# A change to a kernel

A Trainium2 kernel in Tile. Each change is traced through the code before it is run; then its result is given, and at the end why.

## The inputs

From the reference program:

~~~python
D_MODEL = 1024
BATCH = 1
SEQ = 256
DEPTH = 2
D_FF = 2752
HEAD_DIM = 64
HEAD_SLOTS = 16
NUM_BUCKETS = 32
T5_MAX_EXACT = 16
T5_MAX_DIST = 128
Q_BLOCK = 128
GATHER_Q_BLOCK = 32
RMS_EPS = 1e-6
NEG_INF = -1e30
MLA_HEADS = 8
MLA_NOPE = 64
MLA_ROPE = 32
MLA_V = 64
MLA_Q_LORA = 256
MLA_KV_LORA = 128
ROPE_THETA = 10000.0
NSA_HEADS = 8
NSA_GROUPS = 2
NSA_HPG = NSA_HEADS // NSA_GROUPS
NSA_CMP_LEN = 32
NSA_CMP_STRIDE = 16
NSA_CMP_HID = 256
NSA_SLC_BLOCK = 64
NSA_SLC_TOP = 8
NSA_WINDOW = 512
NSA_FORCED = 1e6
DIL_PAIRS = ((128, 1), (512, 4), (2048, 16))
DIL_HPG = 4
DIL_SLOTS = len(DIL_PAIRS) * DIL_HPG
MOBA_HEADS = 4
MOBA_BLOCK = 256
MOBA_TOP = 3
EV_SPLITS = (MLA_Q_LORA, MLA_KV_LORA, MLA_ROPE, NSA_HEADS * HEAD_DIM) + (NSA_GROUPS * HEAD_DIM,) * 6 + (3 * NSA_HEADS,)
EV_COLS = sum(EV_SPLITS)
EV_OUT = MLA_HEADS * MLA_V + NSA_HEADS * HEAD_DIM
OD_SPLITS = (DIL_SLOTS * HEAD_DIM,) * 3 + (MOBA_HEADS * HEAD_DIM,) * 3
OD_COLS = sum(OD_SPLITS)
def setup_inputs(seed: int = 0) -> dict:
    key = jax.random.key(seed)
    keys = iter(jax.random.split(key, 32))
    def nrm(shape, scale):
        return jax.random.normal(next(keys), shape, jnp.float32) * scale
    return {
        'x': nrm((BATCH, SEQ, D_MODEL), 1.0),
        'c': nrm((BATCH, D_MODEL), 1.0),
        't5_bias': nrm((NUM_BUCKETS, HEAD_SLOTS), 0.5),
        'ada_w': nrm((DEPTH, D_MODEL, 9 * D_MODEL), D_MODEL ** -0.5),
        'ada_b': nrm((DEPTH, 9 * D_MODEL), 0.02),
        'norm_g': 1.0 + nrm((DEPTH, 3, D_MODEL), 0.05),
        'ffn_w_in': nrm((DEPTH, 2, D_MODEL, 2 * D_FF), D_MODEL ** -0.5),
        'ffn_w_out': nrm((DEPTH, 2, D_FF, D_MODEL), D_FF ** -0.5),
        'ev_w_in': nrm((N_EVEN, D_MODEL, EV_COLS), D_MODEL ** -0.5),
        'ev_w_out': nrm((N_EVEN, EV_OUT, D_MODEL), EV_OUT ** -0.5),
        'mla_q_norm_g': 1.0 + nrm((N_EVEN, MLA_Q_LORA), 0.05),
        'mla_kv_norm_g': 1.0 + nrm((N_EVEN, MLA_KV_LORA), 0.05),
        'mla_w_uq': nrm((N_EVEN, MLA_Q_LORA, MLA_HEADS * (MLA_NOPE + MLA_ROPE)), MLA_Q_LORA ** -0.5),
        'mla_w_ukv': nrm((N_EVEN, MLA_KV_LORA, MLA_HEADS * (MLA_NOPE + MLA_V)), MLA_KV_LORA ** -0.5),
        'mla_qk_g': 1.0 + nrm((N_EVEN, 2, MLA_NOPE + MLA_ROPE), 0.05),
        'nsa_cmp_pe': nrm((N_EVEN, 2, NSA_CMP_LEN, HEAD_DIM), 0.1),
        'nsa_cmp_w1': nrm((N_EVEN, 2, NSA_CMP_LEN * HEAD_DIM, NSA_CMP_HID), (NSA_CMP_LEN * HEAD_DIM) ** -0.5),
        'nsa_cmp_w2': nrm((N_EVEN, 2, NSA_CMP_HID, HEAD_DIM), NSA_CMP_HID ** -0.5),
        'nsa_qk_g': 1.0 + nrm((N_EVEN, 2, HEAD_DIM), 0.05),
        'od_w_in': nrm((N_ODD, D_MODEL, OD_COLS), D_MODEL ** -0.5),
        'od_w_out': nrm((N_ODD, OD_OUT, D_MODEL), OD_OUT ** -0.5),
        'dil_qk_g': 1.0 + nrm((N_ODD, 2, HEAD_DIM), 0.05),
        'moba_qk_g': 1.0 + nrm((N_ODD, 2, HEAD_DIM), 0.05),
    }
def setup_inputs(seed=0):
    import zlib
    import numpy as np
    out = dict(_drawn_inputs(seed))
    spreads = {}
    factors = {'mla_q_norm_g': 8.0,
     'mla_kv_norm_g': 4.141,
     'mla_qk_g': 8.0,
     'nsa_cmp_pe': 4.83,
     'nsa_qk_g': 8.0,
     'dil_qk_g': 8.0,
     'moba_qk_g': 8.0}
    for name, (base, spread) in spreads.items():
        noise = np.random.default_rng([zlib.crc32(name.encode()), seed]).standard_normal(out[name].shape)
        drawn = base * np.exp(spread * noise) if base else spread * noise
        out[name] = jnp.asarray(drawn.astype(out[name].dtype))
    for name, factor in factors.items():
        out[name] = (out[name] * factor).astype(out[name].dtype)
    return out
~~~

## The kernel

This version passes the check below. Parts that the changes do not touch are left out, as marked.

~~~python
import math
from contextlib import ExitStack
import numpy as np
import concourse.bass as bass
import concourse.tile as tile
from concourse import mybir
from concourse._compat import with_exitstack
F32 = mybir.dt.float32
I32 = mybir.dt.int32
F32R = mybir.dt.float32r
AF = mybir.ActivationFunctionType
OP = mybir.AluOpType
AX = mybir.AxisListType
S = 256
# ... lines 15 to 36 left out
):
    nc = tc.nc
    V, A, G, T = nc.vector, nc.scalar, nc.gpsimd, nc.tensor
# ... lines 40 to 42 left out
    slots = ctx.enter_context(tc.tile_pool(name="slots", bufs=NS))
    hl = ctx.enter_context(tc.tile_pool(name="hl", bufs=HLN))
    keep = ctx.enter_context(tc.tile_pool(name="keep", bufs=1))
    small = ctx.enter_context(tc.tile_pool(name="small", bufs=4))
    psum = ctx.enter_context(tc.tile_pool(name="psum", bufs=4, space=bass.MemoryType.PSUM))
    dram = ctx.enter_context(tc.tile_pool(name="dram", bufs=1, space=bass.MemoryType.DRAM))
    ctx.enter_context(tc.manual_schedule())
    def acc():
        return psum.tile([128, 512], F32, tag="acc", name="acc")
    def wps():
        return psum.tile([128, 512], F32, tag="w", name="wps")
    jobs, tiles, done_flags = [], {}, []
# ... lines 55 to 61 left out
    live = []
    def pump():
        while nxt[0] < len(jobs):
# ... lines 65 to 74 left out
            t = slots.tile([128, SLOT], F32, name="slot")
# ... lines 76 to 102 left out
    def settle():
        while owed:
# ... lines 105 to 121 left out
        h = pool.tile([128, width], F32R, tag="H", name="H")
# ... lines 123 to 136 left out
    def piece(i):
        settle()
        while len(ready) <= i:
# ... lines 140 to 142 left out
    def pop(n=1, ahead=True):
# ... lines 144 to 146 left out
        while ahead and prep():
# ... lines 148 to 192 left out
                  (h == 1 or u == 10) and kk + 2 == nk)
    def o_piece(f, u, ft):
        rows = 64 if (u, ft) == (10, 1) else 128
        add_piece(("o", f, u), lambda t: t[0:rows, 1024 * ft:1024 * ft + 1024], ident_dst, rows, 1024, ft == 1)
    def ffn_stream(f, ada, first=None):
        ada = list(ada)
        n = len(ada)
        share = [0, 1, 3, 5, 7, 8, 8] if first else [n * c // 5 for c in range(6)] + [n]
        phase[0] = f
        for c in range(6):
            for kh in range(4 if c < 5 else 2):
                if c == 0 and kh == 2 and first:
                    first()
                ab_job(f, c, kh)
            if c:
                o_job(f, 2 * c - 1)
            o_job(f, 2 * c)
            if f == 0 and c == 2:
                add_job("bias", lambda: write_bias())
            for a in ada[share[c]:share[c + 1]]:
                ada_job(*a)
        for u in range(11):
            if u == 0 and first:
                for uu in range(2):
                    for kp in range(2):
                        u_piece(f, uu, kp)
                for uu in range(2):
                    for kp in range(2, 4):
                        u_piece(f, uu, kp)
            elif not (u == 1 and first):
                for kp in range(4):
                    u_piece(f, u, kp)
            if 0 < u < 9:
                for ft in range(2):
                    o_piece(f, u - 1, ft)
        for u in range(8, 11):
            for ft in range(2):
                o_piece(f, u, ft)
    def norm_ada(n):
        i, b = divmod(n, 3)
        return [(i, 6 * b + s) for s in (0, 2, 1, 3)]
    def gate_ada(n):
        i, b = divmod(n, 3)
        return [(i, 6 * b + s) for s in (4, 5)]
# ... lines 237 to 243 stand in the diff
    EVA = ((0, 2), (1, 0), (1, 2))
    EVC = (((0, 0, 416), (416, 928, 384)), ((0, 416, 512), (512, 1312, 408)))
    ev_ada = [(*a, (jh,)) for a in plan_ada["ev"] for jh in range(2)]
    for h in range(2):
        m = (800, 920)[h]
        phase[0] = ("ev", -1)[h]
        for kh in range(4):
            add_job(("evi", h, kh), [(
                lambda t, m=m, d=d, n=n: t[:, 0:2 * m].rearrange("p (k c) -> p k c", k=2)[:, :, d:d + n],
                AP(ev_w_in, kh * 256 * 1720 + c, [[1720, 128], [128 * 1720, 2], [1, n]])) for d, c, n in EVC[h]])
            for k in range(2):
                add_piece(("evi", h, kh), lambda t, k=k, m=m: t[:, m * k:m * k + m], ident_dst, 128, m, k == 1)
            if (h, kh) in EVA:
                ada_job(*ev_ada.pop(0))
    add_job(("uq",), [
        (lambda t: t[:, 0:1536].rearrange("p (k c) -> p k c", k=2),
         AP(mla_w_uq, 0, [[768, 128], [128 * 768, 2], [1, 768]]))])
    add_job(("ukv",), [(lambda t: t[:, 0:1024], AP(mla_w_ukv, 0, [[1024, 128], [1, 1024]]))])
    for kv in range(2):
        for z in range(2):
            add_job(("w1", kv, z), [(
                lambda t: t[:, 0:2048].rearrange("p (k c) -> p k c", k=8),
                AP(nsa_cmp_w1, kv * 2048 * 256 + z * 1024 * 256, [[256, 128], [128 * 256, 8], [1, 256]]))])
    for a in ev_ada:
        ada_job(*a)
    for j in range(4):
        add_job(("evo", j), [(
            lambda t: t[:, 0:2048].rearrange("p (k c) -> p k c", k=2),
            AP(ev_w_out, 256 * j * D, [[D, 128], [128 * D, 2], [1, D]]))] if j < 2 else [(
                lambda t, g=g: t[64 * g:64 * g + 64, 0:2048].rearrange("p (k c) -> p k c", k=2),
                AP(ev_w_out, (512 + 256 * g + 128 * (j - 2)) * D, [[D, 64], [64 * D, 2], [1, D]])) for g in range(2)])
        for k in range(2):
            add_piece(("evo", j), lambda t, k=k: t[:, 1024 * k:1024 * k + 1024], ident_dst, 128, 1024, k == 1)
    ffn_stream(1, plan_ada["f1"])
    ffn_stream(2, plan_ada["f2"])
    od_ada = list(plan_ada["od"])
    for q in range(6):
        phase[0] = "od" if q < 2 else -1
        for kh in range(2):
            add_job(("odi", q, kh), [(
                lambda t: t[:, 0:2048].rearrange("p (k c) -> p k c", k=4),
                AP(od_w_in, kh * 512 * 3072 + (0, 1, 2, 4, 5, 3)[q] * 512, [[3072, 128], [128 * 3072, 4], [1, 512]]))])
            if q in (1, 3) and kh == 0:
                ada_job(*od_ada.pop(0))
            for k in range(2):
                add_piece(("odi", q, kh), lambda t, k=k: t[:, 1024 * k:1024 * k + 1024], ident_dst, 128, 1024, k == 1)
    for a in od_ada:
        ada_job(*a)
# ... lines 292 to 297 left out
    ffn_stream(3, plan_ada["f3"])
# ... lines 299 to 369 left out
    def half_mean(v, m):
        V.tensor_scalar(v, v, 0.5 / m, 0.5 * EPS, op0=OP.mult, op1=OP.add)
    modS, modG, gates = {}, {}, {}
    def ada_steps(i, s, factor, eng):
        b, q = divmod(s, 6)
        n = 3 * i + b
        st = []
        first = n == 0 and q in (0, 2)
        def begin():
            st.append(small.tile([128, 512], F32, tag="ada", name="ada", bufs=3))
            if q >= 4:
                G.memset(st[0], 0.0)
                G.dma_start(st[0][0:1, :], AP(ada_b, i * 9 * D + s * 512, [[512, 1], [1, 512]]))
        def part(jh, js):
            if not st:
                begin()
            w = take(("ada", i, s, jh))[:, 0:2048].rearrange("p (j c) -> p j c", j=4)
            c4 = cact[:, 4 * jh:4 * jh + 4]
            a = st[0]
            if eng is V:
                for j in js:
                    if first and j == 3:
                        if jh == 0:
                            st.append(acc())
                        for c in range(4):
                            T.matmul(st[1][:, c:c + 1], lhsT=w[:, 3, 128 * c:128 * c + 128], rhs=c4[:, 3:4],
                                     start=jh == 0 and c == 0, stop=False, skip_group_check=True)
                    elif jh == 0 and j == 0 and q < 4:
                        V.tensor_scalar(a, w[:, j], c4[:, j:j + 1], None, op0=OP.mult)
                    else:
                        V.scalar_tensor_tensor(a, w[:, j], c4[:, j:j + 1], a, op0=OP.mult, op1=OP.add)
            else:
                G.tensor_tensor(w, w, c4[:, :, None].to_broadcast([128, 4, 512]), op=OP.mult)
                G.tensor_tensor(w[:, 0:2], w[:, 0:2], w[:, 2:4], op=OP.add)
                if jh == 0 and q < 4:
                    G.tensor_tensor(a, w[:, 0], w[:, 1], op=OP.add)
                else:
                    G.tensor_tensor(w[:, 0], w[:, 0], w[:, 1], op=OP.add)
                    G.tensor_tensor(a, a, w[:, 0], op=OP.add)
            if js[-1] == 3:
                done(("ada", i, s, jh))
        def finA():
            if q >= 4:
                st.extend(keep.tile([128, 512], F32R, tag="ytmp", name="ahl", bufs=2) for _ in range(2))
                A.activation(st[1], st[0], AF.Copy)
                owed.append(lambda: V.tensor_tensor(st[2], st[0], st[1].bitcast(F32), op=OP.subtract))
        def finB():
            settle()
            ps = st[1] if first else (acc if n == 0 and q < 4 else wps)()
            if q >= 4:
                if q == 4:
                    gates[n] = keep.tile([128, D], F32, tag="gate", name="gate", bufs=1)
                for z in range(2):
                    T.matmul(ps, lhsT=onesr, rhs=st[1 + z], start=z == 0, stop=z == 1)
                A.activation(gates[n][:, (q - 4) * 512:(q - 3) * 512], ps, AF.Copy, scale=factor)
                return
            for c in range(4):
                T.matmul(ps[:, c:c + 1], lhsT=st[0][:, 128 * c:128 * c + 128], rhs=ones,
                         start=c == 0 and not first, stop=c == 3, skip_group_check=True)
            bcol = vec[i][:, 4 * s:4 * s + 4]
            c0 = 4 * (q % 2)
            if q < 2:
                if n not in modS:
                    modS[n] = const.tile([128, 8], F32, name=f"modS{n}")
                V.tensor_tensor(modS[n][:, c0:c0 + 4], ps[:, 0:4], bcol, op=OP.add)
            else:
                if n not in modG:
                    modG[n] = const.tile([128, 8], F32, name=f"modG{n}")
                o = modG[n][:, c0:c0 + 4]
                V.scalar_tensor_tensor(o, ps[:, 0:4], 1.0, bcol, op0=OP.add, op1=OP.add)
                V.tensor_tensor(o, o, vec[2][:, 8 * n + c0:8 * n + c0 + 4], op=OP.mult)
        cut = ((0, 1), (2, 3)) if eng is V else ((0, 1, 2, 3),)
        return begin, [(("ada", i, s, jh), lambda jh=jh, js=js: part(jh, js)) for jh in range(2) for js in cut], finA, finB
    bgq, fins, tick = [], [], [0]
    TRE, TRF, TRO = 3, 4, 4
    SPL = (1, 0, 0)
    LB = nc.sync, nc.sync, nc.sync
    OF = (7, 8, 9, 10)
    TTJ = 5
    PRE = 1
    OG, FG, RG = 3, 4, 1
    C0, NT = 1, 3
# ... lines 452 to 457 stand in the diff
    def bg_fill(lst, eng=V):
        steps = [(3 * i + s // 6, ada_steps(i, s, 1.0 if (3 * i + s // 6) % 3 == 1 else 0.5, eng)) for i, s in lst]
        for z, (_, (_, parts, fa, fb)) in enumerate(steps):
            nb_ = steps[z + 1][1][0] if z + 1 < len(steps) and lst[z + 1][1] % 6 >= 4 else None
            def last(p=parts[-1][1], fa=fa, fb=fb, nb_=nb_, fbt=FBG if lst[z][1] % 6 >= 4 else FB):
                p()
                if nb_:
                    nb_()
                fins.append((tick[0] + 2, fa))
                fins.append((tick[0] + fbt, fb))
            for nm, p in parts[:-1]:
                bgq.append((index[nm], p))
            bgq.append((index[parts[-1][0]], last))
        if steps and lst[0][1] % 6 >= 4:
            steps[0][1][0]()
    def due(force=False):
        while fins and (force or fins[0][0] <= tick[0]):
            fins.pop(0)[1]()
    def bg(n=2):
        tick[0] += 1
        due()
        lim = index[pieces[npre[0]][0]] if npre[0] < len(pieces) else len(jobs)
        while bgq and n > 0 and bgq[0][0] < min(lim, nxt[0]):
            n -= 1
            bgq.pop(0)[1]()
    def bg_next():
        if len(fins) > 1:
            due(True)
        bgq.pop(0)[1]()
    def bg_flush():
        while bgq:
            bg_next()
        due(True)
    def xtile():
        return keep.tile([128, 1152], F32, tag="xn", name="xn", bufs=3)
    def norm_scale(t, v):
        r = small.tile([128, 1], F32, tag="nr", name="nr")
        rsqrt(r, v, 1)
        xn = xtile()[:, 0:D]
        V.tensor_scalar(xn, xs[t], r, None, op0=OP.mult)
        return xn
    def norm_turn(two, bank):
        pss = []
        for t, q, xn in two:
            pss.append(bank())
            for k in range(4):
                T.transpose(pss[-1][:, 128 * k:128 * k + 128], xn[:, (4 * q + k) * 128:(4 * q + k + 1) * 128], ident)
        return pss
    def norm_T(n, two, y, pss):
        yH, yL = y
        yts = []
        for z, ((t, q, _), ps) in enumerate(zip(two, pss)):
            yt = keep.tile([128, 4, 128], F32, tag="ytmp", name="ytmp", bufs=2)
            for k in range(4):
                kk = 4 * q + k
                src = ps[:, 128 * k:128 * k + 128]
                g, sh = modG[n][:, kk:kk + 1], modS[n][:, kk:kk + 1]
                if z == 0:
                    V.tensor_scalar(yt[:, k], src, g, sh, op0=OP.mult, op1=OP.add)
                else:
                    A.activation(yt[:, k], src, AF.Identity, bias=sh, scale=g)
            yts.append(yt)
        for yt, (t, q, _) in zip(yts, two):
            qs, tsl = slice(4 * q, 4 * q + 4), slice(128 * t, 128 * t + 128)
# ... lines 522 to 547 left out
    class Block:
# ... lines 549 to 561 left out
        def tr(self, t, bank=wps):
# ... lines 563 to 567 left out
            norm_T(self.n + 1, two, self.y, norm_turn(two, bank))
# ... lines 569 to 585 left out
    def ffn(f, blk, ada, begin=None):
        n = (0, 2, 3, 5)[f]
        if not begin:
            bg_fill(ada)
        with (es0 if f == 0 else ExitStack()) as es:
# ... lines 591 to 594 left out
            if not begin:
                more()
            fp = fp0 if f == 0 else es.enter_context(tc.tile_pool(name=f"ffn{f}", bufs=2))
            st = {}
            o = None
            def mmU(ab, t, kp, m, h, l):
                yH, yL = blk.y
                for kk in range(2):
                    k = 2 * kp + kk
                    tsl = slice(128 * t, 128 * t + 128)
                    sl = slice(kk * 2 * m, (kk + 1) * 2 * m)
                    mm3(ab[:, 0:2 * m], yH[:, t, k], yL[:, t, k], h[:, sl], l[:, sl], k == 0, k == 7)
            def silu(u, ab, m, ts=(0, 1)):
                for t in ts:
                    s = fp.tile([128, 256], F32, tag="s", name="s", bufs=2)
                    A.activation(s[:, 0:m], ab[t][:, 0:m], AF.Silu)
                    gt = fp.tile([128, 256], F32, tag="g", name="g", bufs=4)
                    V.tensor_tensor(gt[:, 0:m], s[:, 0:m], ab[t][:, m:2 * m], op=OP.mult)
                    st[u, t] = gt
            def TT(u, ts, bank=wps):
                m = 256 if u < 10 else 192
                if ts[0] == 0:
                    st[u, "T"] = fp.tile([128, 2, 2, S], F32R, tag="gT", name="gT", bufs=3)
                gT = st[u, "T"]
                ps = bank()
                for ft in range(2):
                    mm = min(128, m - 128 * ft)
                    for t in ts:
                        T.transpose(ps[0:mm, 256 * ft + 128 * t:256 * ft + 128 * t + 128],
                                    st[u, t][:, 128 * ft:128 * ft + mm], ident)
                tsl = slice(128 * ts[0], 128 * ts[-1] + 128)
                if m == 256:
                    split_evac((gT[:, 0, :, tsl], gT[:, 1, :, tsl]),
                               ps.rearrange("p (f c) -> p f c", f=2)[:, :, tsl])
                else:
                    for ft, mm in ((0, 128), (1, 64)):
                        split_evac((gT[0:mm, 0, ft, tsl], gT[0:mm, 1, ft, tsl]),
                                   ps[0:mm, 256 * ft + 128 * ts[0]:256 * ft + 128 * ts[-1] + 128])
            def O(u, t, ft, h, l, qs=(0, 1)):
                mm = 64 if (u, ft) == (10, 1) else 128
                gT = st[u, "T"]
                tsl = slice(128 * t, 128 * t + 128)
                for q in qs:
                    sl = slice(512 * q, 512 * q + 512)
                    mm3(o[t][q], gT[0:mm, 0, ft, tsl], gT[0:mm, 1, ft, tsl], h[0:mm, sl], l[0:mm, sl],
                        u == 0 and ft == 0, u == 10 and ft == 1)
            def step():
                pop()
                bg(1)
            if begin:
                abs_ = begin(mmU)
                bg_fill(ada)
                for u in range(2):
                    silu(u, abs_[u], 256)
                late_setup()
            else:
                abs_ = [[wps(), wps()] for _ in range(2)]
                blk.res(1, AHF)
                for j in range(HLN + XN):
                    mmU(abs_[j // 4][0], 0, j % 4, 256, *piece(j))
                    if j == TRF:
                        piece(HLN + XN - 1)
                        blk.tr(1, acc)
                silu(0, abs_[0], 256, (0,))
                for j in range(HLN + XN):
                    mmU(abs_[j // 4][1], 1, j % 4, 256, *piece(0))
                    pop()
                    if j == 3:
                        silu(0, abs_[0], 256, (1,))
                    if j == TTJ:
                        TT(0, (0, 1), acc)
                for j in range(HLN + XN, 8):
                    for t in range(2):
                        mmU(abs_[1][t], t, j % 4, 256, *piece(0))
                    step()
                silu(1, abs_[1], 256)
            o = [[acc(), acc()] for _ in range(2)]
            if begin:
                TT(0, (0, 1))
            for ft in range(2):
                for t in range(2):
                    O(0, t, ft, *piece(0))
                step()
            for u in range(2, 11):
                m = 256 if u < 10 else 192
                ab = [wps(), wps()]
                for kp in range(4):
                    for t in range(2):
                        mmU(ab[t], t, kp, m, *piece(0))
                    if kp == 0:
                        TT(u - 1, (0, 1))
                    step()
                silu(u, ab, m)
                if u == 10:
                    bg_flush()
                    break
                if begin and u == 8:
                    setup_cm.__exit__(None, None, None)
                    more()
# ... lines 694 to 726 left out
    def attention(ap, units, stile, lag, fill=lambda i: None):
        n = len(units)
        nbmax = max(len(u["br"]) for u in units)
        st = {}
        def s0(i):
            u = units[i]
            st[i] = []
            for qT, kT, _, _ in u["br"]:
                ps = wps()
                T.matmul(ps[:, 0:128], lhsT=qT[:, 0:128], rhs=kT[:, 0:128], start=True, stop=True)
                T.matmul(ps[:, 128:384], lhsT=qT[:, 128:256], rhs=kT[:, 0:256], start=True, stop=True)
                st[i].append(ps)
        def logits(i):
# ... lines 740 to 742 left out
            for b, (_, _, M, _) in enumerate(u["br"]):
                ps = st[i][b]
# ... lines 745 to 752 left out
            st[i] = (s, nm)
        def exps(i):
            s, nm = st[i]
# ... lines 756 to 760 left out
            st[i] = (s, den)
        def scale(i):
            u = units[i]
            nb = len(u["br"])
            p, den = st[i]
# ... lines 766 to 778 left out
        def turns(i):
            p, _ = st[i]
            pss = []
            for b in range(len(units[i]["br"])):
                ps = acc()
# ... lines 784 to 786 left out
            st[i] = pss
        def out_of(i):
            pt = ap.tile([128, nbmax, 384], F32, tag="PT", name="PT", bufs=2)
            for b, ps in enumerate(st[i]):
# ... lines 791 to 794 left out
            st[i] = pt
        def s3(i):
            pair = [(units[j], st.pop(j), j % 2) for j in (i - 1, i)]
            o = acc()
            first = True
            if "extra" in units[i]:
                units[i]["extra"](o)
                first = False
            for b in range(nbmax):
                for z in range(2):
                    for u, pt, hp in pair:
# ... lines 806 to 809 left out
                        T.matmul(o[64 * hp:64 * hp + 64, 128 * z:256], lhsT=v[z], rhs=pt[:, b, 256 * z:256 + 128 * z],
                                 start=first and b == 0 and z == 0, stop=b == nb - 1 and z == 1,
                                 skip_group_check=True)
            st["o"] = (units[i]["dst"], o)
        def s4():
            if "o" in st:
                d, o = st.pop("o")
# ... lines 817 to 842 left out
    def out_proj(oT, nj, n):
        o = [[acc(), acc()] for _ in range(2)]
# ... lines 845 to 852 left out
            for t in range(2):
                mm(t, j, *piece(0))
            pop()
        for t in range(2):
            for j in range(HLN - 1):
                split[0] = G if t and j < OG else V
                mm(t, nj - HLN + j, *piece(0 if t else j))
                if t:
                    pop()
            for q in range(2):
                mm(t, nj - 1, *piece(0 if t else HLN - 1), qr=(q,))
            split[0] = V
            if t:
                blk.tr(0)
                pop()
            else:
                blk.res(0)
        return blk
    def load_bias(dst, b0, eng):
        for a in range(0, 128, NCOPY):
            eng.dma_start(dst[a:a + NCOPY], AP(scr, b0 * NCOPY * 384 + 127 - a,
                                             [[383, NCOPY], [NCOPY * 384, dst.shape[1]], [1, 256]]))
    def even(blk, ada):
        bg_fill(ada)
        pa = [[acc(), acc()] for _ in range(2)]
        pb = []
        def mm(a, h, t, k, ph, pl):
            yH, yL = blk.y
            tsl = slice(128 * t, 128 * t + 128)
            for z, (d, _, n) in enumerate(EVC[h]):
                mm3(a[t][z][:, 0:n], yH[:, t, k], yL[:, t, k], ph[:, d:d + n], pl[:, d:d + n], k == 0, k == 7)
        def proj1(k0, k1):
            for k in range(k0, k1):
                for t in range(2):
                    mm(pb, 1, t, k, *piece(0))
                pop()
                bg(PB[k])
        with tc.tile_pool(name="hlev", bufs=4) as ph:
            open_extra(ph, 4, ("ev",), 800)
            blk.res(1, AHE)
            for k in range(8):
                mm(pa, 0, 0, k, *piece(k))
                if k == TRE:
                    piece(7)
                    blk.tr(1)
# ... lines 898 to 903 stand in the diff
            vml = [ep.tile([128, 8, 64], F32, name=f"vml{t}") for t in range(2)]
            qT = ep.tile([128, 4, S], F32, name="qTn")
            kT = ep.tile([128, 2, S], F32, name="kTn")
            gt = ep.tile([128, 2, 24], F32, name="gt")
            VB = ep.tile([128, 4, 2, 64], F32, name="VB")
            PcT = ep.tile([128, S], F32, name="PcT")
            hT = ep.tile([128, 128], F32, name="hT")
            cc = ep.tile([30, 2, 64], F32, name="cc")
            kcT = ep.tile([128, 2, 16], F32, name="kcT")
            Pc = ep.tile([128, 16, 16], F32, name="Pc")
            w2 = ep.tile([128, 2, 2, 64], F32, name="w2")
            G.dma_start(w2, AP(nsa_cmp_w2, 0, [[64, 128], [256 * 64, 2], [128 * 64, 2], [1, 64]]))
            G.memset(kcT, 0.0)
            G.memset(Pc, 0.0)
            e1_cm = tc.tile_pool(name="ev1", bufs=1)
            e1 = e1_cm.__enter__()
            rtab = e1.tile([128, 2, 2, 2, 32], F32, name="rtab")
            for t in range(2):
                for q in range(2):
                    G.tensor_tensor(rtab[:, t, q, 0, :], rope[:, t, 0:32], ropeg[:, q, :], op=OP.mult)
                    G.tensor_tensor(rtab[:, t, q, 1, 0:16], rope[:, t, 32:48], ropeg[:, q, 16:32], op=OP.mult)
                    G.tensor_tensor(rtab[:, t, q, 1, 16:32], rope[:, t, 48:64], ropeg[:, q, 0:16], op=OP.mult)
            def rot(dst, src, nh, tab):
                t1 = e1.tile([128, 8, 32], F32, name="rot1", tag="rot1")
                t2 = e1.tile([128, 8, 32], F32, name="rot2", tag="rot2")
                G.tensor_tensor(t1[:, 0:nh], src, tab[:, None, 0, :].to_broadcast([128, nh, 32]), op=OP.mult)
                G.tensor_tensor(t2[:, 0:nh, 0:16], src[:, :, 16:32],
                                tab[:, None, 1, 0:16].to_broadcast([128, nh, 16]), op=OP.mult)
                G.tensor_tensor(t2[:, 0:nh, 16:32], src[:, :, 0:16],
                                tab[:, None, 1, 16:32].to_broadcast([128, nh, 16]), op=OP.mult)
                G.tensor_tensor(dst, t1[:, 0:nh], t2[:, 0:nh], op=OP.add)
            pb.extend([wps(), wps()] for _ in range(2))
            proj1(0, 2)
            c32 = ((0, 256, 256), (256, 384, 128), (384, 416, 32))
            cqn = [e1.tile([128, 416], F32, name=f"cqn{t}") for t in range(2)]
            kn = [ep.tile([128, 2, 128], F32, name=f"kn{t}") for t in range(2)]
            qn = ep.tile([128, 2, 4, 2, 64], F32, name="qn")
            jk = xtile()
            ss = small.tile([128, 2, 3], F32, tag="mss", name="mss")
            rr = small.tile([128, 2, 3], F32, tag="mrr", name="mrr")
            for t in range(2):
                for q, (c0, c1, m) in enumerate(c32):
                    A.activation(jk[:, 0:c1 - c0], pa[t][0][:, c0:c1], AF.Square, accum_out=ss[:, t, q:q + 1])
            kcd = xtile()[:, 0:1024].rearrange("p (t a b c) -> p t a b c", t=2, a=4, b=2)
            for t in range(2):
                A.activation(kcd[:, t], pa[t][1][:, 0:256].rearrange("p (a c) -> p a c", a=4)[:, :, None, :]
                             .to_broadcast([128, 4, 2, 64]), AF.Copy)
            for q, (_, _, m) in enumerate(c32):
                half_mean(ss[:, :, q], m)
            rsqrt(rr.rearrange("p a b -> p (a b)"), ss.rearrange("p a b -> p (a b)"), 6)
            for t in range(2):
                V.tensor_copy(kn[t][:, 0], pa[t][1][:, 256:384])
                for q, (c0, c1, _) in enumerate(c32):
                    V.tensor_scalar(cqn[t][:, c0:c1], pa[t][0][:, c0:c1], rr[:, t, q:q + 1], None, op0=OP.mult)
            krt = e1.tile([128, 2, 32], F32, name="krt")
            for t in range(2):
                rot(krt[:, t:t + 1], cqn[t][:, None, 384:416], 1, rtab[:, t, 1])
            proj1(2, 4)
            cT = e1.tile([128, 3, S], F32, name="cT")
            for q in range(3):
                ps = acc()
                for t in range(2):
                    T.transpose(ps[:, 128 * t:128 * t + 128], cqn[t][:, 128 * q:128 * q + 128], ident)
                scaled_evac(cT[:, q, :], ps[:, 0:256], vcol(32 + q))
            T4 = keep.tile([128, 4, S], F32, tag="gate", name="T4", bufs=1)
            for t in range(2):
                ps = acc()
                for a in range(4):
                    T.transpose(ps[:, 128 * a:128 * a + 128], kcd[:, t, a].rearrange("p a c -> p (a c)"), ident)
                pv = ps.rearrange("p (a c) -> p a c", a=4)
                V.tensor_copy(T4[0:64, :, 128 * t:128 * t + 128], pv[0:64])
                if t == 0:
                    V.tensor_copy(T4[64:128, :, 0:127], pv[64:128, :, 1:128])
                else:
                    V.tensor_copy(T4[64:128, :, 127:255], pv[64:128])
            AA = xtile()[:, 0:1024].rearrange("p (v i a) -> p v i a", v=2, i=16)
            G.memset(AA[:, :, :, 30:32], 0.0)
            for kv in range(2):
                pe = vec[3][:, 16 * kv:16 * kv + 16]
                for g in range(2):
                    src = T4[:, 2 * kv + g, :].rearrange("p (n r) -> p r n", r=16)
                    for z in range(2):
                        G.tensor_tensor(AA[:, kv, 8 * z:8 * z + 8, 15 * g:15 * g + 15],
                                        src[:, 0:16:2, z:z + 15],
                                        pe[:, 8 * z:8 * z + 8, None].to_broadcast([128, 8, 15]), op=OP.add)
            proj1(4, 6)
            wuq = take(("uq",))[:, 0:1536].rearrange("p (k c) -> p k c", k=2)
            qps = [[acc(), acc()] for _ in range(2)]
            for t in range(2):
                for z, (c0, c1) in enumerate(((0, 480), (480, 768))):
                    for k in range(2):
                        T.matmul(qps[t][z][:, 0:c1 - c0], lhsT=cT[:, k, 128 * t:128 * t + 128],
                                 rhs=wuq[:, k, c0:c1], start=k == 0, stop=k == 1)
            done(("uq",))
            hsp = ((0, 5), (5, 8))
            ssq = small.tile([128, 2, 16], F32, tag="ssq", name="ssq")
            rq = small.tile([128, 2, 16], F32, tag="rq", name="rq")
            for t in range(2):
                jk = xtile()
                for z, (h0, h1) in enumerate(hsp):
                    A.activation(jk[:, h0 * 96:h1 * 96], qps[t][z][:, 0:(h1 - h0) * 96], AF.Square)
                jq = jk[:, 0:768].rearrange("p (h c) -> p h c", c=96)
                V.tensor_reduce(ssq[:, t, 0:8], jq[:, :, 0:64], axis=AX.X, op=OP.add)
                V.tensor_reduce(ssq[:, t, 8:16], jq[:, :, 64:96], axis=AX.X, op=OP.add)
            half_mean(ssq[:, :, 0:8], 64)
# ... lines 1009 to 1025 left out
            kps = [[acc(), acc()] for _ in range(2)]
# ... lines 1027 to 1051 left out
            ph = acc()
# ... lines 1053 to 1065 left out
            def turn(src, dst, sc, t):
                for hh in range(2):
                    ps = acc()
# ... lines 1069 to 1094 left out
            with tc.tile_pool(name="ev2", bufs=1) as e2:
# ... lines 1096 to 1106 left out
                def nsaT(t):
                    tsl = slice(128 * t, 128 * t + 128)
                    ps = acc()
# ... lines 1110 to 1112 left out
                    ps = acc()
# ... lines 1114 to 1116 left out
                def fold():
                    hold["p"] = acc()
# ... lines 1119 to 1128 left out
                def c1():
                    hv = hT.rearrange("p (v k c) -> p v k c", v=2, k=2)
                    pc = hold["p"] = acc()
# ... lines 1132 to 1137 left out
                def c2():
                    ps = hold["p"] = acc()
                    T.matmul(ps[:, 0:64], lhsT=cp[0:30, CP_SEL:CP_SEL + 128], rhs=cc[:, 1], start=True, stop=True)
                    half_mean(sk, 64)
                    rsqrt(rk, sk, 1)
                    V.tensor_scalar(kcn, cc[:, 0:1, :].to_broadcast([30, 2, 64]), rk, None, op0=OP.mult)
                    A.activation(vrep, ps[:, 0:64], AF.Copy)
                def c3():
                    ps = hold["p"] = acc()
                    T.transpose(ps[:, 0:30], kcn.rearrange("p a c -> p (a c)"), ident[0:30, 0:30])
                    for g in range(2):
                        gs = slice(64 * g, 64 * g + 64)
                        V.tensor_scalar(kcT[gs, g, 0:15], ps[gs, 15 * g:15 * g + 15], gk["n"][gs], None, op0=OP.mult)
                def c4():
                    V.tensor_tensor(VB.rearrange("p a g c -> p (a g) c"), vrep[:, None, :].to_broadcast([128, 8, 64]),
                                    cp[:, CP_HM:CP_HM + 8, None].to_broadcast([128, 8, 64]), op=OP.mult)
                    ps = hold["p"] = acc()
                    psv = ps[:, 0:256].rearrange("q (t h n) -> q t h n", t=2, h=8)
                    for t in range(2):
                        for p in range(4):
                            T.matmul(psv[:, t, 2 * p:2 * p + 2, :], lhsT=qT[:, p, 128 * t:128 * t + 128], rhs=kcT,
                                     start=True, stop=True)
                def c5():
                    psv = hold["p"][:, 0:256].rearrange("q (a n) -> q a n", n=16)
                    V.tensor_tensor(Sc, psv[:, :, 0:15], bias_c.rearrange("q t h n -> q (t h) n"), op=OP.add)
                    V.tensor_reduce(cm, Sc, axis=AX.X, op=OP.max)
                    V.tensor_tensor(Sc, Sc, cm[:, :, None].to_broadcast([128, 16, 15]), op=OP.subtract)
                    A.activation(Sc, Sc, AF.Exp)
                def c6():
                    S4 = Sc.rearrange("q (t h) n -> q t h n", t=2)
                    V.tensor_tensor(S4, S4, mc01[:, :, None, :].to_broadcast([128, 2, 8, 15]), op=OP.mult)
                    V.tensor_reduce(cd, Sc, axis=AX.X, op=OP.add)
                    V.tensor_scalar(cd, cd, 1e-30, None, op0=OP.max)
                    V.reciprocal(cd, cd)
                    c4d = cd.rearrange("q (t p g) -> q t p g", t=2, g=2)
                    V.tensor_tensor(c4d, c4d, gt.rearrange("q t (g p b) -> q t p g b", g=2, p=4)[:, :, :, :, 0], op=OP.mult)
                    V.tensor_tensor(Pc[:, :, 0:15], Sc, cd[:, :, None].to_broadcast([128, 16, 15]), op=OP.mult)
                def c7():
                    ps = hold["p"] = acc()
                    for t in range(2):
                        T.transpose(ps[:, 128 * t:128 * t + 128],
                                    Pc[:, 8 * t:8 * t + 8, :].rearrange("q h n -> q (h n)"), ident)
                def c8():
                    V.tensor_copy(PcT, hold["p"][:, 0:256])
                chain = [c0, c1, c2, c3, c4, c5, c6, c7, c8]
                def fill(i):
                    if i == C0 - 1:
                        fold()
                    if i in (NT, NT + 1):
                        nsaT(i - NT)
                    if C0 <= i < C0 + 9:
                        chain[i - C0]()
                    bg(PA[i])
                    if i >= 13:
                        prep(True)
                gv = gt.rearrange("q t (h b) -> q h b t", b=3)
                o2 = []
                def dst2(p):
                    if not o2:
                        o2.append(ybuf(1, F32R).rearrange("p (j z c) -> p j z c", j=4, z=2))
                    return o2[0][:, p, 0, :], o2[0][:, p, 1, :]
                def mk2(p, g):
                    h = 4 * g + p
                    def extra_(o_):
                        T.matmul(o_[:, 0:256], lhsT=VB[:, p].rearrange("p g c -> p (g c)"), rhs=PcT, start=True,
                                 stop=False, skip_group_check=True)
                    gs = slice(64 * g, 64 * g + 64)
                    return dict(br=[(qT[gs, p, :], kT[gs, b, :], ba[:, h, :],
                                     [vn[t][:, b, 64 * g:64 * g + 64] for t in range(2)]) for b in range(2)],
                                extra=extra_, gate=gv[:, h, 1:3, :], dst=lambda: dst2(p))
                units = [dict(br=[(qTm[:, h, :], kTm[:, h, :], cmask, [vml[t][:, h, :] for t in range(2)])],
                              dst=(oT[:, h // 2, 0, :], oT[:, h // 2, 1, :])) for h in range(8)]
                sx = [xtile().rearrange("p (b c) -> p b c", b=3) for _ in range(3)]
                free = [(x, b) for x in range(3) for b in range(3)]
                def ring(nb_):
                    got = [free.pop(0) for _ in range(nb_)]
                    free.extend(got)
                    return [sx[x][:, b] for x, b in got]
                attention(e2, units + [mk2(p, g) for p in range(4) for g in range(2)], ring, 2, fill)
                bg_flush()
                return out_proj(lambda j: (oT[:, j, 0], oT[:, j, 1]) if j < 4 else
                                (o2[0][:, j - 4, 0], o2[0][:, j - 4, 1]), 8, 1)
    def odd(blk, ada):
        bg_fill(ada)
        def mm(a, t, kp, h, l):
            yH, yL = blk.y
            tsl = slice(128 * t, 128 * t + 128)
            for kk in range(2):
                k = 2 * kp + kk
                mm3(a[t], yH[:, t, k], yL[:, t, k], h[:, 512 * kk:512 * kk + 512],
                    l[:, 512 * kk:512 * kk + 512], k == 0, k == 7)
        a01 = [[acc(), acc()] for _ in range(2)]
        with tc.tile_pool(name="hlod", bufs=4) as ph:
            open_extra(ph, 4, ("od",))
            blk.res(1, AHO)
            for j in range(8):
                mm(a01[j // 4], 0, j % 4, *piece(j))
                if j == TRO:
                    piece(7)
                    blk.tr(1)
# ... lines 1238 to 1241 left out
        with tc.tile_pool(name="od", bufs=1) as op_:
# ... lines 1243 to 1283 left out
            def proj(c):
                a = [(wps if c == 2 else acc)() for _ in range(2)]
                for kp in range(4):
# ... lines 1287 to 1289 left out
                    if c < 2 + POB:
                        bg(1)
# ... lines 1292 to 1294 left out
            def trans(c):
                for qn, m, h0, kind in nat.pop(c, []):
                    for t in range(2):
                        ps = wps()
# ... lines 1299 to 1311 left out
            with tc.tile_pool(name="od2", bufs=1) as o2:
# ... lines 1313 to 1328 left out
                def fill(i):
                    bg(PO[i])
# ... lines 1331 to 1333 left out
    def transpose_rows(r):
        n = rows[r].shape[0]
        ps = acc()
        T.transpose(ps[:, 0:n], rows[r], ident[0:n, 0:n])
        A.activation(vec[r], ps[:, 0:n], AF.Copy)
    def late_setup():
# ... lines 1340 to 1344 left out
        for k in range(4):
            ps = acc()
# ... lines 1347 to 1352 left out
        ps = acc()
# ... lines 1354 to 1361 left out
    def startup(mmU):
        ab = [[wps(), wps()] for _ in range(2)]
        bg_fill(norm_ada(0))
# ... lines 1365 to 1382 left out
        pss = norm_turn(two[0], acc)
# ... lines 1384 to 1387 left out
        for q in range(2):
            due(True)
            norm_T(0, two[q], blk0.y, pss)
            if q == 0:
                piece(3)
                pss = norm_turn(two[1], acc)
# ... lines 1394 to 1405 left out
    blk = ffn(0, blk0, plan_ada["f0"], begin=startup)
    blk = even(blk, plan_ada["ev"])
    with ExitStack() as es12:
        blk = ffn(1, blk, plan_ada["f1"])
        blk = ffn(2, blk, plan_ada["f2"])
    blk = odd(blk, plan_ada["od"])
    ffn(3, blk, plan_ada["f3"])
# ... lines 1413 to 1451 left out
def kernel(**inputs):
# ... lines 1453 to 1460 left out
    for name, a in every:
        a = _np.ascontiguousarray(a)
        arrays[f"in_{name}_dram"] = a
        args.append(nc.dram_tensor(f"in_{name}_dram", a.shape, _mybir.dt.from_np(a.dtype), kind="ExternalInput").ap())
    for i, (shape, dtype) in enumerate(_OUTS):
        dt = _mybir.dt.from_np(_np.dtype(dtype))
        args.append(nc.dram_tensor(f"out_{i}_dram", shape, dt, kind="ExternalOutput").ap())
# ... lines 1468 to 1471 left out
~~~

## The check

Each version is built for the chip and then run in the instruction-level simulator with its race detector on. The run must end, and the outputs must be finite and agree with the reference within bounds. A version can fail by a data race, a semaphore race, a deadlock, NaN or inf, wrong values, a read of memory that it has not written, or a refusal by the build. The simulator fills memory that was never written with NaN and refuses most reads of bytes that still belong to an earlier tile. Tile gives a tile its slot at its first write; tiles of one tag take their slots in the order in which the code first writes them, while other ready work may be reordered; a deadlock over slots is found when the kernel is built.

## Change 1, to the kernel above

~~~diff
--- before.py
+++ after.py
@@ -237,7 +237,7 @@
     add_job("x", lambda: [nc.sync.dma_start(xs[t], AP(x_in, t * 128 * D, [[D, 128], [1, D]])) for t in range(2)])
     for a in norm_ada(0)[0:2]:
         ada_job(*a)
-    plan_ada = {"f0": gate_ada(0) + norm_ada(1) + norm_ada(2)[0:2], "ev": gate_ada(1) + norm_ada(2)[2:4],
+    plan_ada = {"f0": gate_ada(0) + norm_ada(1) + norm_ada(2)[0:2], "ev": norm_ada(2)[2:4] + gate_ada(1),
                 "f1": gate_ada(2) + norm_ada(3) + norm_ada(4)[0:2], "f2": norm_ada(4)[2:4] + gate_ada(3) + norm_ada(5),
                 "od": gate_ada(4), "f3": gate_ada(5)}
     ffn_stream(0, plan_ada["f0"], first=lambda: [ada_job(*a) for a in norm_ada(0)[2:4]])
@@ -452,6 +452,7 @@
     AHE, AHF, AHO = 1, 1, 1
     FB, FBG = 5, 5
     PA = 1, 1, 1, 1, 1, 1, 1, 1, 1, 1, 1, 1, 1, 1, 1, 1, 1, 1, 1, 0
+    PC = 1, 1, 1, 1, 1, 1, 1, 1
     PB = 1, 1, 1, 1, 1, 1, 1, 1
     PO = 1, 1, 1, 1, 1, 1, 1, 1, 1, 1, 1, 0
     POB = 2
@@ -898,6 +899,7 @@
             for k in range(8):
                 mm(pa, 0, 1, k, *piece(0))
                 pop()
+                bg(PC[k])
             close_extra()
         with tc.tile_pool(name="ev", bufs=1) as ep:
             vn = [ep.tile([128, 2, 128], F32, name=f"vn{t}") for t in range(2)]
~~~

### Trace

1. The hunks in order.
 - `plan_ada["ev"]` goes from (0,10),(0,11),(0,13),(0,15) to (0,13),(0,15),(0,10),(0,11). It feeds both `ev_ada` (stream jobs) and `even`'s `bg_fill`.
 - A new tuple `PC` holds eight ones.
 - `bg(PC[k])` enters the second `pa` loop of `even`. It can run ada parts (slots, tag "ada") and `finA`/`finB` closures (PSUM tag "w", `modS`/`modG`, tag "gate").

2. Do stream order and background order still agree? `ev_ada` expands the plan into eight jobs, three placed by `EVA` after ("evi",0,2), ("evi",1,0) and ("evi",1,2), the rest after the w1 jobs. `bg_fill(ada)` walks the same list. Both now start (0,13,0), (0,13,1), (0,15,0), so the indices rise together.

3. Does an accumulator start uninitialised? For s=13, q=1; for s=15, q=3. `begin` runs inside `part` because `st` is empty, and `elif jh == 0 and j == 0 and q < 4` makes the first V op a plain write. For s=10, `nb_` is set at z=1 because `lst[2][1] % 6` is 4, so the memset and bias DMA precede its parts. For s=11 it is set at z=2. Every accumulator has a first writer.

4. Is the "gate" tag (bufs=1) disturbed? `gates[1]` is allocated in the finB of s=10, now behind eight earlier parts, hence later than before. T4 comes after `proj1(2, 4)`. The move is away from T4.

5. Which bank does a finB take? For n=2, `first` is false and `acc if n == 0 and q < 4 else wps` gives `wps()`. Tag "w" has 4 buffers, and "acc" has the other 4 banks. `pa` holds the four acc banks. `pb.extend([wps(), wps()] for _ in range(2))` holds all four w banks, first written at k=0 of `proj1`, with `k == 7` as the last matmul into each.

6. Ticks are counted from the start of `even`. The preceding `bg_flush` forces all older fins out. Before the change there were only proj1's eight calls: four parts at ticks 1 to 4, finB registered for 4+5=9, and proj1 ended at tick 8. No finB fell inside it.

7. After the change the PC loop gives ticks 1 to 8 and proj1 gives ticks 9 to 16. Parts of (0,13): two for jh 0, two for jh 1. The gate is `bgq[0][0] < min(lim, nxt[0])`. All eight h=0 pieces are prepared in the first `pa` loop (`piece(7)`), so `lim` is at least ("evi",1,0), above (0,13,0). The first two parts run once that job is issued, which the already prepared ("evi",0,3), a later job, proves. They go at ticks 1 and 2.

8. Parts 3 and 4 need ("evi",1,0) fully prepared. The pops of the PC loop free buffers for h=1 pieces through `while ahead and prep()`. `prep` and HLN are in left-out lines, but `piece(k)` up to 7 with four extra buffers implies HLN of at least 4. So by tick 8 four h=1 pieces can be ready. The fourth part lands at some c from 4 to 8, and `fins.append((tick[0] + fbt, fb))` with FB=5 gives tick 9 to 13. Even c=11 gives 16, still a proj1 call. With c=4, finB fires at proj1 k=0, right after its matmuls; with c=8, at k=4.

9. What does that finB meet? `T.matmul(ps[:, c:c + 1], ...)` is the first write of a fifth w tile. Every `w` slot is held by a `pb` tile, which is released only after its matmuls for the remaining k through 7 and its later evacuation. Those matmuls are written after finB on the same TensorE queue. The Trainium skill, on PSUM, says matmuls start and complete in program order; `manual_schedule` is entered too. The finB matmul waits for the release, and the release waits for matmuls behind it. Could another bank serve? All four w buffers are `pb`, each with matmuls still to come, so none is free.

10. Would a firing at k=7 escape? V would receive `V.tensor_tensor(modS[n]...)` or its modG counterpart before the evacuation of `pb`. The evacuation lines are left out, so this case stays unproved; step 8 puts the first firing earlier.

11. Other places: the (0,15) finB comes later and meets the same banks. The added bg calls in the PC loop issue V parts only, with SBUF operands, and q<4 makes finA empty. No unwritten read appears.

12. Ranking: the slot cycle of step 9 is met while Tile assigns slots at build and does not depend on timing. Its remaining uncertainty is the unseen `prep` lookahead, which would need to lag very far to avoid it. The forecast is a deadlock over the "w" PSUM slots in `proj1`.

Verdict before the run: it deadlocks (chance of passing: 5 in 100).

### Result

The version deadlocked.

~~~text
DeadlockException: Deadlock detected!
Tile wps_2239 (needed by I-2240, InstMatmult from kernel.py::427) is waiting for a slot of tag 'w' of pool 'psum' (bufs=4); all of that tag's slots are held by wps_2219, wps_2220, wps_2221, wps_2222.
Tile H_2257 (needed by I-2259, InstActivation from kernel.py::125) is waiting for a slot of tag 'H' (without tag= or offset=, a tile's tag is its name) of pool 'hl' (bufs=4); all of that tag's slots are held by H_2118, H_2136, H_2148, H_2235.
Tile slot_2261 (needed by I-2262, InstDMACopy from kernel.py::77) is waiting for a slot of tag 'slot' (without tag= or offset=, a tile's tag is its name) of pool 'slots' (bufs=8); all of that tag's slots are held by slot_1811, slot_1917, slot_2003, slot_2124, slot_2126, slot_2128, slot_2154, slot_2156.
If the tiles on a line above must be live at the same time, raise bufs= for their tag or give some of them another tag.
  line 1470, in kernel: with _tile.TileContext(nc) as tc:
~~~

## Trying a fix

Step 9 found it: wps_2239, first written by I-2240 at line 427 in `finB`, needs a fifth "w" slot while wps_2219 to wps_2222 are the four `pb` banks. The H and slot waits likely follow. The pending `finB` must be written before `pb`.

~~~diff
--- before.py
+++ after.py
@@ -935,4 +935,5 @@
                                 tab[:, None, 1, 16:32].to_broadcast([128, nh, 16]), op=OP.mult)
                 G.tensor_tensor(dst, t1[:, 0:nh], t2[:, 0:nh], op=OP.add)
+            due(True)
             pb.extend([wps(), wps()] for _ in range(2))
             proj1(0, 2)
~~~

The (0,13) `finB` is written before `pb`, so its bank is read and released ahead of them. With four H buffers, all h=1 pieces are ready at proj1 k=3, tick 12, at the earliest; (0,15) then ends at tick 13 and its `finB` falls at 18, past tick 16. The "ada" tag needs three tiles at most. The risk is a fourth (0,13) part later than tick 8, or trouble in left-out lines after `proj1`. Chance of passing: 85 in 100.

The patched version passed the check.

The patched version passed; it was not run on a chip. The run confirms that flushing `fins` before `pb` removes the slot cycle. It does not show the forecast's tick counts, which rest on the left-out `prep`. The patch cures the fault and keeps the plan order and `PC`. It gives up the delay of that `finB`, and a fourth (0,13) part at ticks 9 to 11 would bring the cycle back, with its `finB` at ticks 14 to 16, still in `proj1`.

## Why change 1 failed

The deciding rule is Tile's: a tile gets its slot at its first write, as given with the check, and a slot is released only after its holder's last use, so with all four `w` slots held by `pb` a new `w` tile written amid `proj1` must wait for a bank whose last matmuls come after it on the same engine under `manual_schedule`. In the version before the change, background work in `even` started with `proj1`: the earliest `finB` was due at tick 9, and `proj1` ended at 8.

On a chip. The build stops while the instructions are being ordered, so no program exists and nothing reaches a chip.

The trace in hindsight. The forecast was right, and step 9 decided it. Step 6's arithmetic for the old version and step 8's c=4 case, tick 9, recount correctly.

Step 8's range for the fourth part, 4 to 8, rested on the left-out `prep`. The message shows a fifth `w` tile requested while four are held. Its ids suggest c=4, and the pass of the patched version fits a fourth part done by tick 8.

The message also gives four `H` buffers, which step 8 only bounded. With them, step 11's claim that the (0,15) `finB` "meets the same banks" looks doubtful: (0,15,1) is queued after the w1 jobs, so by the try's count that `finB` comes due at tick 18 at the earliest, after `proj1`. The patched version's pass fits this but does not isolate it. Step 10's late firing stays open (not run).

To carry over. When background calls are added ahead of a phase that holds every buffer of a PSUM tag, recount the ticks at which delayed closures fire, and check which tag each closure allocates against the tiles of that tag whose later matmuls or evacuation are still to come at that tick.
